# A change to a kernel

A Trainium2 kernel in Tile. Each change is traced through the code before it is run; then its result is given, and at the end why.

## The inputs

From the reference program:

~~~python
D_MODEL = 1024
BATCH = 1
SEQ = 512
DEPTH = 1
ROPE_THETA = 500000.0
POS_OFFSET_MAX = 4096
MLA_HEADS = 8
MLA_NOPE = 64
MLA_ROPE = 32
MLA_V = 64
Q_LORA = 256
KV_LORA = 128
ATTN_QBLOCK = 128
MOBA_HEADS = 8
MOBA_HD = 64
MOBA_ROT = MOBA_HD // 4
MOBA_BLOCK = 256
MOBA_TOPK = 3
MOBA_QCHUNK = 128
MIX_WIDTH = MLA_HEADS * MLA_V + MOBA_HEADS * MOBA_HD
IN_COLS = Q_LORA + KV_LORA + MLA_ROPE + 3 * MOBA_HEADS * MOBA_HD
N_EXPERTS = 32
MOE_TOPK = 4
D_FF = 1024
SWIGLU_LIMIT = 7.0
SWIGLU_ALPHA = 1.702
MOE_BLOCK = 128
DN_ALPHA = (2.0 * DEPTH) ** 0.25
DN_BETA = (8.0 * DEPTH) ** -0.25
kernel_name = 'hymba_mla_moba_gptoss_deepnorm'
~~~

The reference program's inputs, by name, type and shape:

~~~text
x: float32 [1, 512, 1024]
positions: int32 [1, 512]
w_in: float32 [1, 1024, 1952]
q_a_norm: float32 [1, 256]
w_q_b: float32 [1, 256, 768]
kv_a_norm: float32 [1, 128]
w_kv_b: float32 [1, 128, 1024]
w_o: float32 [1, 1024, 1024]
ln1_g: float32 [1, 1024]
ln1_b: float32 [1, 1024]
w_router: float32 [1, 1024, 32]
b_router: float32 [1, 32]
w_gate: float32 [1, 32, 1024, 1024]
b_gate: float32 [1, 32, 1024]
w_up: float32 [1, 32, 1024, 1024]
b_up: float32 [1, 32, 1024]
w_down: float32 [1, 32, 1024, 1024]
b_down: float32 [1, 32, 1024]
ln2_g: float32 [1, 1024]
ln2_b: float32 [1, 1024]
~~~

## The kernel

This version passes the check below. Parts that the changes do not touch are left out, as marked.

~~~python
import math
from contextlib import ExitStack
import numpy as np
import concourse.bass as bass
import concourse.tile as tile
from concourse import mybir
from concourse._compat import with_exitstack
F32 = mybir.dt.float32
F32R = mybir.dt.float32r
BF16 = mybir.dt.bfloat16
I32 = mybir.dt.int32
AF = mybir.ActivationFunctionType
ALU = mybir.AluOpType
AX = mybir.AxisListType
PSUM = bass.MemoryType.PSUM
DRAM = bass.MemoryType.DRAM
P = 128
T = 512
NT = T // P
D = 1024
KD = D // P
E = 32
FF = 1024
DN_ALPHA = 2.0 ** 0.25
NLARGE = 16
NFIX = 2
NEG = -1.0e30
NBMAX = 64
NWARM = 32
RANK_OF_STEP = [0, 1]
for _i in range(NLARGE - 2):
    RANK_OF_STEP += [NLARGE + _i, 2 + _i]
RANK_OF_STEP += [E - 2, E - 1]
LARGE = [r < NLARGE for r in RANK_OF_STEP]
NXTRA = 9
XTRA0, XTRA1 = 10, 181
_C = {}
def _const_array():
    cols = []
    def put(name, a):
        a = np.asarray(a, np.float32)
        off = sum(c.shape[1] for c in cols)
        _C[name] = (off, a.shape[1])
        cols.append(a)
    p = np.arange(P)
    put("ident", np.eye(P))
    put("iota", np.tile(np.arange(T)[None, :], (P, 1)))
    ia = (500000.0 ** (-np.arange(0, 32, 2) / 32.0)).astype(np.float32)
    ib = (500000.0 ** (-np.arange(0, 16, 2) / 16.0)).astype(np.float32)
    put("invrow", np.tile(np.concatenate([ia, ib])[None, :], (P, 1)))
    put("invT", (np.where(p % 32 < 16, -1.0, 1.0) * ia[p % 16])[:, None])
    tb = np.zeros((P, 2 * NT), np.float32)
    tb[:, :NT] = p[:, None]
    tb[:, NT:] = (np.arange(NT) * P)[None, :]
    put("tokid", tb)
    key = (E - 1 - np.arange(E)).astype(np.float32)
    for i in range(NFIX):
        key[i] += 200000.0 + 50000.0 * (NFIX - i)
    put("keyrow", np.tile(key[None, :], (P, 1)))
    put("keycol", key[p % E][:, None])
    put("eid", (p % E)[:, None])
    seq = np.asarray(RANK_OF_STEP, np.float32)
    sb = np.full((P, 2 * E), -1.0, np.float32)
    sb[96:128, 0:E] = seq
    sb[0:32, E:] = seq
    sb[64:96, E:] = seq
    put("seqblk", sb)
    put("seqrow", np.tile(seq[None, :], (P, 1)))
    put("iodup", np.tile(np.concatenate([np.arange(64)] * 2 + [np.arange(64, 96)] * 4)[None, :], (P, 1)))
    pad = np.stack([T + p % 64, T + 64 + p % 32], 1)
    put("padrow", pad)
    put("padidx", np.stack([2 * pad[:, 0] + p // 64, 4 * pad[:, 1] + p // 32], 1))
    put("rowmul", np.tile(np.array([[2.0, 4.0]]), (P, 1)))
    put("j64", np.tile((64.0 * np.arange(8))[None, :], (P, 1)))
    return np.ascontiguousarray(np.concatenate(cols, 1))
CONST = _const_array()
def _const_bf16():
    import ml_dtypes
    p = np.arange(P)
    a = np.concatenate([np.eye(P), np.where(p[None, :] <= p[:, None], 0.0, NEG), p[:, None] < p[None, :],
                        np.ones((P, P))], 1)
    return np.ascontiguousarray(a.astype(ml_dtypes.bfloat16))
CONSTB = _const_bf16()
@with_exitstack
def kernel_body(ctx: ExitStack, tc: tile.TileContext, a: dict, out: bass.AP, dbg=None):
    nc = tc.nc
    dbg = dbg or {}
    V, S, G, PE = nc.vector, nc.scalar, nc.gpsimd, nc.tensor
    cp = ctx.enter_context(tc.tile_pool(name="cp", bufs=1))
    ring = ctx.enter_context(tc.tile_pool(name="ring", bufs=8))
    dr = ctx.enter_context(tc.tile_pool(name="dr", bufs=1, space=DRAM))
    def rtile(name, dt=F32):
        return ring.tile([P, 4096], dt, tag="ring", name=name)
    NW = CONST.shape[1]
    x1d = dr.tile([T, D], F32, name="x1d")
    accd = dr.tile([T + 96, D], F32, name="accd")
    accd2, accd4 = accd.rearrange("t (h d) -> (t h) d", h=2), accd.rearrange("t (h d) -> (t h) d", h=4)
    hq, hk = rtile("hq"), rtile("hk")
    hxh, hxl = rtile("hxh", F32R), rtile("hxl", F32R)
    hwk, hpt, hwv, hat = (rtile(n) for n in ("hwk", "hpt", "hwv", "hat"))
    def k8(ap):
        return ap.rearrange("p (k t) -> p k t", k=KD)
    xh, xl, xT, wQ, wK, wV, attnT, qmT, kmT = (k8(t_) for t_ in (hxh, hxl, hq, hat, hwk, hwv, hat, hq, hk))
    wA = hpt[:, 0:3328].rearrange("p (k c) -> p k c", k=KD)
    wqb = hwv[:, 0:2048].rearrange("p (k c) -> p k c", k=2)
    wkvb = hwv[:, 2048:3072]
    vml = hat[:, 2048:4096].rearrange("p (j t) -> p j t", j=4)
    wo = [t_.rearrange("p (k c) -> p k c", k=4) for t_ in (hwk, hwv)]
    PTb = [hpt[:, 1024 * i:1024 * i + 1024].rearrange("p (s c) -> p s c", s=2) for i in range(2)]
    pb0 = hpt[:, 2048:3072].rearrange("p (s c) -> p s c", s=2)
    cst = cp.tile([P, NW], F32, name="cst")
    def C(name):
        o, n = _C[name]
        return cst[:, o:o + n]
    post = cp.tile([P, NT], I32, name="post")
    gT = cp.tile([P, 3], F32, name="gT")
    cstb = cp.tile([P, 4, P], BF16, name="cstb")
    identb, cmaskb, ustrb, onesb = (cstb[:, i, :] for i in range(4))
    epst = cp.tile([P, 3], F32, name="epst")
    dumm = epst[:, 2:3]
    tokc = cp.tile([P, NT - 1, 3], BF16, name="tokc")
    ms = ctx.enter_context(tc.manual_schedule())
    posb_i = hk[:, 0:512].bitcast(I32)
    nc.sync.dma_start(wA[:, 0], a["wA"][:, 0])
    for ts_ in (slice(0, 256), slice(256, 512)):
        nc.sync.dma_start(xT[:, 0, ts_], a["xT"][:, 0, ts_])
    for c0, c1 in ((1, 2), (2, 4), (4, 6), (6, 8)):
# ... lines 128 to 142 left out
    pp = ctx.enter_context(tc.tile_pool(name="pp", bufs=8, space=PSUM))
    def bank(name):
        return pp.tile([P, 512], F32, tag="b", name=name)
    wsrc = cp.tile([P, P], BF16, name="wsrc")
# ... lines 147 to 150 left out
    pE = tc.alloc_tile_pool(name="pE", bufs=1, side="right")
    qkT = pE.tile([P, 8, T], F32, name="qkT")
    vmo = pE.tile([P, NT, 512], F32, name="vmo")
    pB = tc.alloc_tile_pool(name="pB", bufs=1)
    def wsplit(src, n, name):
        h = pB.tile([P, 512], F32R, tag="wh", name="h" + name, bufs=3)
        l = pB.tile([P, 512], F32R, tag="wl", name="l" + name, bufs=3)
        S.copy(h[:, 0:n], src)
        V.tensor_tensor(l[:, 0:n], src, h[:, 0:n].bitcast(F32), ALU.subtract)
        return h, l
    def proj_k(ps, k, h, l, n, ts_=range(NT)):
        for t in ts_:
            o = ps[t][:, 0:n]
            tt = slice(t * P, (t + 1) * P)
            PE.matmul(o, xh[:, k, tt], h[:, 0:n], start=(k == 0), stop=False)
            PE.matmul(o, xh[:, k, tt], l[:, 0:n], start=False, stop=False)
            PE.matmul(o, xl[:, k, tt], h[:, 0:n], start=False, stop=(k == KD - 1))
    INV2PI = 1.0 / (2.0 * math.pi)
    MAGIC = 12582912.0
# ... lines 170 to 184 left out
    cs = pB.tile([P, 2, NT, 24], F32, name="cs")
    posf = pB.tile([P, NT], F32, name="posf")
    ang = pB.tile([P, NT, 24], F32, name="ang")
    nb0 = pB.tile([P, NT, 24], F32, name="nb0")
    sins = []
    def trig():
        V.tensor_copy(posf, post)
        V.tensor_tensor(ang, posf.unsqueeze(2).to_broadcast([P, NT, 24]),
                        C("invrow").unsqueeze(1).to_broadcast([P, NT, 24]), ALU.mult)
        yield from sincos(ang, nb0, cs[:, 1], cs[:, 0])
        V.tensor_scalar(angT, posb_i, C("invT"), None, ALU.mult)
        yield from sincos(angT, nbT, sinT, cosT)
# ... lines 197 to 199 left out
    cosT = pB.tile([P, T], F32, name="cosT")
    pjA = [bank(f"pjA{t}") for t in range(NT)]
    tq = trig()
    for k in range(KD):
        if k == 0:
            h, l = wsplit(wA[:, k, :], 416, f"A{k}")
        for ts_ in (slice(0, 256), slice(256, 512)) if k == 0 else (slice(0, 512),):
            S.copy(xh[:, k, ts_], xT[:, k, ts_])
            V.tensor_tensor(xl[:, k, ts_], xT[:, k, ts_], xh[:, k, ts_].bitcast(F32), ALU.subtract)
# ... lines 209 to 211 left out
        if k >= 3:
            next(tq, None)
    prep_done = [False]
    class Proj:
        def __init__(self):
            self.pend = []
            self.spl = {}
            self.left = 3 * KD * 2
            self.steps = self.gen()
        def adv(self, n=1):
            for _ in range(n):
                next(self.steps, None)
        def split(self, g):
            if g >= 3 * KD or g in self.spl:
                return
            if g == 2 * KD:
                assert prep_done[0]
                nc.sync.dma_start(wV, a["wB"][2])
            w = (wQ, wK, wV)[g // KD]
            self.spl[g] = wsplit(w[:, g % KD, :], 512, f"s{g}")
# ... lines 232 to 254 left out
        def evac(self, ci, t, ps):
# ... lines 256 to 258 left out
            tok = pB.tile([P, 512], F32, tag="tok", name=f"tok{ci}_{t}", bufs=4)
            S.activation(tok, ps, AF.Copy, scale=0.125 if ci == 0 else 1.0)
            tv = tok.rearrange("p (h d) -> p h d", h=8)
            u = pB.tile([P, 8, 2, 8], F32, tag="ropu", name=f"ru{ci}_{t}")
            w_ = pB.tile([P, 8, 2, 8], F32, tag="ropw", name=f"rw{ci}_{t}")
# ... lines 264 to 271 left out
            def tr():
                pt = bank(f"ptok{ci}_{t}")
                for j in range(4):
                    PE.transpose(pt[:, j * P:(j + 1) * P], tok[:, j * P:(j + 1) * P], ident)
                V.tensor_copy(qkT[:, ci * 4:ci * 4 + 4, t * P:(t + 1) * P],
                              pt.rearrange("p (j q) -> p j q", j=4))
            self.pend.append(tr)
    pj = Proj()
    lat = pB.tile([P, NT, 416], F32, tag="lat", name="lat")
    latH = pB.tile([P, 3, T], F32R, name="latH")
    junk = pB.tile([P, 256], BF16, name="junk")
    ss = pB.tile([P, 2, NT], F32, name="ss")
    kro = pB.tile([P, NT, 4, 32], F32, name="kro")
    krt = pB.tile([P, 4, NT, 16], F32, name="krt")
    SC_A = 1.0 / math.sqrt(96.0)
    def squares(*ts_):
        for t in ts_:
            S.activation(junk[:, 0:256], pjA[t][:, 0:256], AF.Square, accum_out=ss[:, 0, t:t + 1])
            S.activation(junk[:, 0:128], pjA[t][:, 256:384], AF.Square, accum_out=ss[:, 1, t:t + 1])
# ... lines 291 to 325 left out
    def vsplit(src, tag, name):
        v = pB.tile([P, 2, 512], F32R, tag=tag, name=name)
        vs = v if len(src.shape) == 2 else v.rearrange("p s (k c) -> p s k c", k=2)
        S.copy(vs[:, 0], src)
        V.tensor_tensor(vs[:, 1], src, vs[:, 0].bitcast(F32), ALU.subtract)
        return vs
    def mm3(ps, hi, lo, h, l, first, last):
        PE.matmul(ps, hi, h, start=first, stop=False)
        PE.matmul(ps, hi, l, start=False, stop=False)
        PE.matmul(ps, lo, h, start=False, stop=last)
    pts = []
    for t in range(NT):
# ... lines 338 to 344 left out
    latL = pB.tile([P, 3, T], F32R, tag="lat", name="latL")
    vk = vsplit(wkvb[:, 0:512], "vw", "vk")
    for t in range(NT):
        ts_ = slice(t * P, (t + 1) * P)
        for j in (2, 0, 1):
            V.scalar_tensor_tensor(latL[:, j, ts_], pts[t][:, j * P:(j + 1) * P], gT[:, j:j + 1],
# ... lines 351 to 367 left out
    for h in range(8):
        if h % 2 == 0:
            vc = vq
        ps = bank(f"pqm{h}")
        cw = slice(h % 2 * P, h % 2 * P + P)
        for k in range(2):
            mm3(ps, vc[:, 0, k, cw], vc[:, 1, k, cw], latH[:, k, :], latL[:, k, :], k == 0, k == 1)
        if h % 2 == 0:
            j = h // 2 + 1
            vq = vsplit(wqb[:, :, 256 * j:256 * j + 256] if j < 4 else wkvb[:, 512:1024], ("pb", "vw")[j % 2], f"vq{j}")
        S.copy(qmT[0:64, h, :], ps[0:64])
        qrt = hpt[:, 512 * (h % 4):512 * (h % 4) + 512]
# ... lines 380 to 386 left out
    for t in range(NT):
        ps = bank(f"pvm{t}")
        ts_ = slice(t * P, (t + 1) * P)
        mm3(ps, latH[:, 2, ts_], latL[:, 2, ts_], vq[:, 0], vq[:, 1], True, True)
        S.copy(vml[:, t, :], ps)
# ... lines 392 to 394 left out
    class Unit:
        count = 0
        def __init__(self, pr, i, pool):
            self.pr, self.i, self.pool = pr, i, pool
            self.n = (i + 1) * P
            self.un = Unit.count
            Unit.count += 1
            self.tg = f"{pr}_{i}"
        def scores(self):
            pr, i, n, pool, tg = self.pr, self.i, self.n, self.pool, self.tg
            mla = pr < 4
            qs = slice(i * P, (i + 1) * P)
            self.sc = sc = [bank(f"sc{tg}_{s}") for s in range(2)]
            for s in range(2):
                lo = 64 * s
                if mla:
                    PE.matmul(sc[s][:, :n], qmT[0:96, 2 * pr + s, qs], kmT[0:96, 2 * pr + s, :n],
                              start=True, stop=False)
                else:
                    PE.matmul(sc[s][:, :n], qkT[lo:lo + 64, pr - 4, qs], qkT[lo:lo + 64, pr, :n],
                              start=True, stop=False)
            for s in range(2):
                PE.matmul(sc[s][:, i * P:n], identb, cmaskb, start=False, stop=True)
            nmrs = pool.tile([P, 4], F32, tag="nm", name="nm" + tg, bufs=3)
            self.nm, self.rs = nmrs[:, 0:2], nmrs[:, 2:4]
            self.pb = pb0 if self.un % 2 else pool.tile([P, 2, T], F32, tag="pb", name="pb" + tg)
# ... lines 421 to 425 left out
        def norm(self):
            n = self.n
            V.reciprocal(self.rs, self.rs)
            for s in range(2):
                V.tensor_scalar(self.pb[:, s, :n], self.pb[:, s, :n], self.rs[:, s:s + 1], None, ALU.mult)
        def trans(self):
            n, i = self.n, self.i
            self.PT = PTb[self.un % 2]
            for s in range(2):
                pt = bank(f"pt{self.tg}_{s}")
                for j in range(i + 1):
                    PE.transpose(pt[:, j * P:(j + 1) * P], self.pb[:, s, j * P:(j + 1) * P], ident)
                if s == 0:
                    V.tensor_copy(self.PT[:, s, 0:n], pt[:, 0:n])
                else:
                    S.copy(self.PT[:, s, 0:n], pt[:, 0:n])
        def av(self):
            pr, i = self.pr, self.i
            pv = bank("av" + self.tg)
            v, hh = (vml, pr) if pr < 4 else (vmo, pr - 4)
            for j in range(i + 1):
                for s in range(2):
                    c0 = (2 * hh + s) * 64
                    PE.matmul(pv[64 * s:64 * s + 64, 0:P], v[:, j, c0:c0 + 64],
                              self.PT[:, s, j * P:(j + 1) * P], start=(j == 0), stop=(j == i))
            S.copy(attnT[:, pr, i * P:(i + 1) * P], pv[:, 0:P])
    pipe = [None, None]
    def run_units(units, fill):
        for u in units:
            p1, p2_ = pipe
            u.scores()
            if p1 is not None:
                p1.trans()
            fill(u, 0)
            if p2_ is not None:
                p2_.av()
            u.norm()
            fill(u, 1)
            pipe[:] = [u, p1]
    seqB = [(pr, i) for i in range(NT) for pr in range(4)] + [(pr, 0) for pr in range(4, 8)]
    mixps = {}
    NSK = 3
    woHL = [t_[:, 0:1024 * NSK].rearrange("p (k c) -> p k c", k=NSK) for t_ in (hxh, hxl)]
    atHL = [t_[:, 1024 * NSK:1280 * NSK].rearrange("p (k c) -> p k c", k=NSK) for t_ in (hxh, hxl)]
    def mix_split():
        for dst, src in [((woHL[0][:, k, c:c + 512], woHL[1][:, k, c:c + 512]), wo[0][:, k, c:c + 512])
                         for k in range(NSK) for c in (0, 512)] + \
                [((atHL[0][:, k], atHL[1][:, k]), attnT[:, k, P:3 * P]) for k in range(NSK)]:
            S.copy(dst[0], src)
            G.tensor_tensor(dst[1], src, dst[0].bitcast(F32), ALU.subtract)
            yield
    msplit = mix_split()
    def mix(t, k):
# ... lines 479 to 481 left out
        for h in range(2):
            hs = slice(512 * h, 512 * h + 512)
            if k < NSK and t in (1, 2):
                aH, aL = (a_[:, k, (t - 1) * P:t * P] for a_ in atHL)
                mm3(ps[h], aH, aL, woHL[0][:, k, hs], woHL[1][:, k, hs], k == 0, False)
                continue
            PE.matmul(ps[h], attnT[:, k, t * P:(t + 1) * P], wo[k // 4][:, k % 4, hs], start=(k == 0),
# ... lines 489 to 492 left out
    def bfill(u, w):
        if u.pr >= 4 or u.i == 3:
            pj.adv(100)
            while pj.pend:
                pj.pend.pop(0)()
            next(msplit, None)
            if u.pr >= 4 and w and u.pr < 7:
                mix(0, u.pr - 4)
        else:
            pj.adv(1)
    run_units([Unit(pr, i, pB) for pr, i in seqB], bfill)
    pB.release()
    accp = ctx.enter_context(tc.tile_pool(name="accp", bufs=1))
    xtra = ctx.enter_context(tc.tile_pool(name="xtra", bufs=1))
    def xtile(name):
        return xtra.tile([P, 4096], F32, tag="x", name=name)
    acc = xtile("acc").rearrange("p (t d) -> p t d", t=NT)
    RT = accp.tile([P, NT, 5, E], BF16, name="RT")
    PG = accp.tile([P, NT, 2 * E], F32, name="PG")
    TTr = accp.tile([P, T], F32R, name="TT")
    TT = TTr.bitcast(F32)
    psel = accp.tile([96, E], BF16, name="psel")
    ordi = accp.tile([1, E], I32, name="ordi")
    nbi = accp.tile([1, 1], I32, name="nbi")
    cnt = accp.tile([P, E + 1], F32, name="cnt")
    rank = accp.tile([P, 1], F32, name="rank")
    capc = accp.tile([P, 1], F32, name="capc")
    nbc = accp.tile([P, 1], F32, name="nbc")
    b3 = accp.tile([96, 2, FF], BF16, name="b3")
    br = accp.tile([P, E], F32, name="br")
    tsn = accp.tile([P, NT, 2], F32, name="tsn")
    xgA = accp.tile([P, KD, 96], F32, name="xgA")
    v0 = accp.tile([P, 6], F32, name="v0")
    sel0 = accp.tile([96, 1], BF16, name="sel0")
    maskd = accp.tile([P, NT, 4, E], BF16, name="maskd")
    pg = accp.tile([P, NT, 4, E], F32, name="pg")
    p2 = tc.alloc_tile_pool(name="p2", bufs=1)
    lng = p2.tile([P, 2, D], F32, name="lng")
    wr = p2.tile([P, KD, E], F32, name="wr")
# ... lines 532 to 535 left out
    def ps_gu(name):
        return bank(name)
    def ps_tr(name):
        return bank(name).rearrange("p (a b) -> p a b", a=4)
    def ps_cb(name):
        return [bank(f"{name}c{c}") for c in range(2)]
    def mat64(ps, xt, w, sel, brow, rot=0, ks=range(KD), st=True):
        for k in ks:
            for c in range(2):
                hf = c ^ rot
                PE.matmul(ps[64 * c:64 * c + 64, :], xt[:, k, 0:64], w[k // 4][:, k % 4, hf * 512:(hf + 1) * 512],
                          start=(st and k == 0), stop=(k == KD - 1 and brow is None))
        if brow is not None and ks[-1] == KD - 1:
            for c in range(2):
                PE.matmul(ps[64 * c:64 * c + 64, :], sel.to_broadcast([96, 64]), brow[:, c * 512:(c + 1) * 512],
                          start=False, stop=True)
    def mat32(o, xt, w, sel, brow, ks=range(KD)):
        for k in ks:
            for c in range(4):
                PE.matmul(o[32 * c:32 * c + 32, :], xt[:, k, 64:96], w[k // 4][:, k % 4, c * 256:(c + 1) * 256],
                          start=(k == 0), stop=False)
        if ks[-1] == KD - 1:
            for c in range(4):
                PE.matmul(o[32 * c:32 * c + 32, :], sel.to_broadcast([96, 32]), brow[:, c * 256:(c + 1) * 256],
                          start=False, stop=True)
    def load_acc(t):
        nc.sync.dma_start(acc[:, t, :], a["x"][t * P:(t + 1) * P, :])
# ... lines 563 to 567 left out
    lnb = p2.tile([P, KD], F32, name="lnb")
# ... lines 569 to 571 left out
    def wtile(name):
        n = nslot[0]
        nslot[0] += 1
        if XTRA0 <= n <= XTRA1 and (n - XTRA0) % NXTRA == 0:
            return xtile(name)
        return rtile(name)
    def wload(src, e, name, nchunk=1, halves=(0, 1)):
        sv = src[e].rearrange("o (p k) f -> p (o k f)", p=P)
        ts = []
        for h in halves:
            w = wtile(f"{name}{h}")
            n = 4096 // nchunk
            for c in range(nchunk):
                nc.sync.dma_start(w[:, n * c:n * c + n], sv[:, 4096 * h + n * c:4096 * h + n * c + n])
            ts.append(w.rearrange("p (k f) -> p k f", k=4))
        return ts
    e0 = bass.ds(0, 1)
    early = [wload(a["w_gate"], e0, "wg0")]
    def load_u0():
        early.append(wload(a["w_up"], e0, "wu0"))
# ... lines 592 to 609 left out
    oh0 = p2.tile([P, NT - 1, 64], BF16, name="oh0")
    ohx = p2.tile([P, 32], F32, name="ohx")
    sel32 = p2.tile([P, E], F32, name="sel32")
    m0 = p2.tile([P, 1], BF16, name="m0")
# ... lines 614 to 616 left out
    def router_const():
        pb_ = bank("prc")
        for k in range(KD):
            PE.matmul(pb_[:, 0:E], lnb[:, k:k + 1].to_broadcast([P, P]), wr[:, k, :], start=(k == 0),
                      stop=(k == KD - 1))
        V.tensor_tensor(br, br, pb_[:, 0:E], ALU.add)
        V.tensor_scalar(sel32, iota[:, 0:E], C("eid"), None, ALU.is_equal)
    def gen_ln(t):
        z = acc[:, t, :]
        st = p2.tile([P, 2, 6], F32, tag="lnst", name=f"lnst{t}", bufs=2)
        mv = p2.tile([P, 2], F32, tag="lnmv", name=f"lnmv{t}", bufs=2)
        nb = p2.tile([P, 1], F32, tag="lnnb", name=f"lnnb{t}", bufs=2)
# ... lines 629 to 635 left out
        for h in range(2):
            hs = slice(512 * h, 512 * h + 512)
            V.scalar_tensor_tensor(z[:, hs], z[:, hs], mv[:, 0:1], lng[:, 0, hs], ALU.subtract, ALU.mult)
        V.reciprocal(nb, nb)
# ... lines 640 to 645 left out
        x1 = x1s[t] = p2.tile([P, D], F32, tag="x1", name=f"x1_{t}")
        for h in range(2):
            hs = slice(512 * h, 512 * h + 512)
            V.scalar_tensor_tensor(x1[:, hs], z[:, hs], nb, lng[:, 1, hs], ALU.mult, ALU.add)
        nc.sync.dma_start(x1d[t * P:(t + 1) * P, :], x1)
# ... lines 651 to 665 left out
        lg = p2.tile([P, E], F32, tag="lg", name=f"lg{t}")
# ... lines 667 to 669 left out
        mx = p2.tile([P, 8], F32, tag="mx8", name=f"mx8{t}")
        mi = p2.tile([P, 8], mybir.dt.uint32, tag="mi8", name=f"mi8{t}")
        tv = p2.tile([P, 4], F32, tag="tv", name=f"tv{t}")
        ts, nv0 = tsn[:, t, 0:1], tsn[:, t, 1:2]
        mif = p2.tile([P, 4], F32, tag="mif", name=f"mif{t}")
        eq = p2.tile([P, 4, E], F32, tag="eq", name=f"eq{t}")
# ... lines 676 to 695 left out
        for t2 in range(t):
            PE.matmul(ppx, onesb, maskd[:, t2, 0, :], start=False, stop=(t2 == t - 1))
        V.scalar_tensor_tensor(pg[:, t, 3, :], ppx, 1.0, maskd[:, t, 0, :], ALU.add, ALU.mult)
        if t < NT - 1:
# ... lines 700 to 704 left out
        if t < NT - 1:
            V.tensor_scalar(va, pos0, 64.0, 32.0, ALU.is_ge, ALU.mult)
            V.tensor_tensor(pos0, pos0, va, ALU.add)
        else:
            V.tensor_scalar(va, p0, 33.0, v0[:, 1:2], ALU.is_ge, ALU.mult)
            V.tensor_scalar(vb, p0, 0.5, 64.0, ALU.is_ge, ALU.mult)
# ... lines 711 to 720 left out
    wdv = a["w_down"][e0].rearrange("o (p k) f -> p (o k f)", p=P)
    e1 = bass.ds(1, 1)
    w64 = bank
    def ln(t, n=1):
        for _ in range(n):
            next(lns[t])
    def bias():
        next(bq, None)
    def load_acc23():
        load_acc(2)
        load_acc(3)
    FILL = {
# ... lines 733 to 743 left out
    def run_fill(fs):
        for f, *args_ in fs:
            f(*args_)
    def cfill(u, w):
        q = 2 * (u.pr - 4) + w
        run_fill(FILL[u.i, q])
    run_units([Unit(pr, i, p2) for i in range(1, NT) for pr in range(4, 8)], cfill)
    def gather_early():
# ... lines 752 to 756 left out
        i0 = p2.tile([64, 1], F32, name="i0")
        ii0 = p2.tile([64, 1], I32, name="ii0")
        V.tensor_reduce(i0, px0[0:64, 0:2], AX.X, ALU.add)
        V.tensor_copy(ii0, i0)
        xg = p2.tile([P, 2, T], F32, tag="pb", name="xg0").rearrange("p a b -> p (a b)")
        G.indirect_dma_start(out=xg[0:64], out_offset=None, in_=x1d[0:(NT - 1) * P, :],
                             in_offset=bass.IndirectOffsetOnAxis(ap=ii0, axis=0))
        V.tensor_copy(v0[:, 0:1], px0[:, 8:9])
        V.tensor_scalar(v0[:, 1:2], v0[:, 0:1], -64.0, 0.0, ALU.add, ALU.max)
        return xg
    def rows64(xg):
        xv = xg.rearrange("n (p k) -> n k p", k=KD)
        for h in range(2):
            pt = ps_tr(f"pxg0{h}")
            for j in range(4):
                PE.transpose(pt[:, j, 0:64], xv[0:64, 4 * h + j, :], ident[0:64, 0:64])
            if h == 0:
                S.copy(xgA[:, 0:4, 0:64], pt[:, :, 0:64])
            else:
                V.tensor_copy(xgA[:, 4:8, 0:64], pt[:, :, 0:64])
    u7, u6 = pipe
# ... lines 778 to 793 left out
        nc.sync.dma_start(dbg["attnT"], attnT)
    mix(3, 6)
    rows64(xg0)
    for h in range(2):
        hs = slice(512 * h, 512 * h + 512)
        ps = mixps[3][h]
        PE.matmul(ps, attnT[:, 7, 3 * P:4 * P], wo[1][:, 3, hs], start=False, stop=True)
        z = acc[:, 3, hs]
        V.scalar_tensor_tensor(z, z, DN_ALPHA, ps, ALU.mult, ALU.add)
        ln(3)
    next1 = [wload(a["w_gate"], e1, "wg1", halves=(0,))]
    V.tensor_scalar(sel0, C("eid")[0:96], 0.0, None, ALU.is_equal)
    pg0 = bank("pg0")
    def g64(*ks):
        mat64(pg0, xgA, early[0], sel0, b3[:, 0, :], ks=ks)
    ln(3, 2)
    S.activation(dumm, epst[:, 0:1], AF.Exp)
    G.tensor_copy(RT[:, :, 0, :], tk[:, 0:NT].unsqueeze(2).to_broadcast([P, NT, E]))
    G.tensor_copy(RT[:, :, 1, :], tk[:, NT:].unsqueeze(2).to_broadcast([P, NT, E]))
    g64(0, 1, 2)
    pu0 = bank("pu0")
    mat64(pu0, xgA, early[1], sel0, None, ks=range(0, 1))
    ln(3)
    next1[0] += wload(a["w_gate"], e1, "wg1", halves=(1,))
    g64(3)
    ln(3)
    g64(4)
    ln(3)
    g64(5)
    ln(3)
    g64(6)
    x3v = x1s[NT - 1].rearrange("n (p k) -> n k p", k=KD)
    px3 = shb[NT - 1]
    for k in range(KD):
        PE.matmul(px3[:, 32 * k:32 * k + 32], x3v[:, k, :], ohx, start=(k == 0), stop=(k == KD - 1))
    S.copy(xgA[:, :, 64:96], px3[:, 0:256].rearrange("p (k n) -> p k n", k=KD))
    g64(7)
    for _ in lns[3]:
        pass
    p2.release()
    pE.release()
    p3 = ctx.enter_context(tc.tile_pool(name="p3", bufs=1))
    xgB = p3.tile([P, KD, 96], F32, name="xgB")
    bd3 = p3.tile([96, D], F32R, name="bd3")
    def bdown_load():
        b = p3.tile([P, D], F32, tag="xg", name="bds")[0:E]
        nc.sync.dma_start(b, a["b_down"])
        return b
    def bdown_prep(b):
        S.copy(bd3[0:32], b)
        S.copy(bd3[64:96], b)
        V.tensor_tensor(bd3[32:64], b, bd3[0:32].bitcast(F32), ALU.subtract)
    def route_oh(n, posc, large):
        No = 256 if large else 128
        oh = p3.tile([P, NT, 256], BF16, tag="oh", name=f"oh{n}")
        V.tensor_tensor(oh[:, :, 0:No], C("iodup")[:, 0:No].unsqueeze(1).to_broadcast([P, NT, No]),
                        posc.to_broadcast([P, NT, No]), ALU.is_equal)
        return oh
    def route_tiles(n):
        xs = p3.tile([P, 2, 8], F32, tag="xs", name=f"xs{n}", bufs=3)
        ix = p3.tile([P, 2], F32, tag="ix", name=f"ix{n}", bufs=4)
        gt = p3.tile([P, 2], F32, tag="gt", name=f"gt{n}", bufs=4)
        ii = p3.tile([P, 1], I32, tag="ii", name=f"ii{n}", bufs=3)
        return xs, ix, gt, ii
    def route_mm(px, oh, rhs_t, large, lo, hi):
        for c in range(2 if large else 1):
            for t in range(NT):
                PE.matmul(px[:, 8 * c + lo:8 * c + hi], oh[:, t, 128 * c:128 * c + 128], rhs_t(t),
                          start=(t == 0), stop=(t == NT - 1))
    def gather(n, ii, ix, large):
        if large:
            V.tensor_copy(ii[0:64], ix[0:64, 0:1])
            V.tensor_copy(ii[64:P], ix[64:P, 1:2])
        else:
            V.tensor_copy(ii, ix[:, 0:1])
        xg = p3.tile([P, D], F32, tag="xg", name=f"xg{n}")
        G.indirect_dma_start(out=xg, out_offset=None, in_=x1d,
                             in_offset=bass.IndirectOffsetOnAxis(ap=ii, axis=0))
        return xg
    def route_info(n, oh, rhs_t, large):
        px = ps_tr(f"px{n}").rearrange("p a b -> p (a b)")
        route_mm(px, oh, rhs_t, large, 0, 5)
        nx = 2 if large else 1
        xs, ix, gt, ii = route_tiles(n)
        V.tensor_copy(xs[:, 0:nx, 0:5], px[:, 0:16].rearrange("p (a b) -> p a b", a=2)[:, 0:nx, 0:5])
        V.tensor_tensor(ix[:, 0:nx], xs[:, 0:nx, 0], xs[:, 0:nx, 1], ALU.add)
        V.tensor_reduce(gt[:, 0:nx], xs[:, 0:nx, 2:5], AX.X, ALU.add)
        return ii, ix, gt
    def route_tokens(n, oh):
        px = bank(f"pxt{n}")
        route_mm(px, oh, lambda t: RT[:, t, 0:2, n], True, 0, 2)
        xs, ix, gt, ii = route_tiles(n)
        V.tensor_copy(xs[:, :, 0:2], px[:, 0:16].rearrange("p (a b) -> p a b", a=2)[:, :, 0:2])
        V.tensor_tensor(ix, xs[:, :, 0], xs[:, :, 1], ALU.add)
        return xs, gather(n, ii, ix, True), ix, gt
    def route_gates(n, oh, xs, xg, ix, gt):
        px = bank(f"pxw{n}")
        route_mm(px, oh, lambda t: RT[:, t, 2:5, n], True, 2, 5)
        V.tensor_copy(xs[:, :, 2:5], px[:, 0:16].rearrange("p (a b) -> p a b", a=2)[:, :, 2:5])
        V.tensor_reduce(gt, xs[:, :, 2:5], AX.X, ALU.add)
        return xg, ix, gt
    def route(n, oh, rhs_t, large):
        ii, ix, gt = route_info(n, oh, rhs_t, large)
        return gather(n, ii, ix, large), ix, gt
    def route_pair(n, oh):
        px = bank(f"px{n}")
        for c in range(2):
            for t in range(NT):
                PE.matmul(px[:, 8 * c:8 * c + 5], oh[:, t, 128 * c:128 * c + 128], RT[:, t, :, n + c],
                          start=(t == 0), stop=(t == NT - 1))
        xs, ix, gt, ii = route_tiles(n)
        V.tensor_copy(xs[:, :, 0:5], px[:, 0:16].rearrange("p (a b) -> p a b", a=2)[:, :, 0:5])
        V.tensor_tensor(ix, xs[:, :, 0], xs[:, :, 1], ALU.add)
        V.tensor_reduce(gt, xs[:, :, 2:5], AX.X, ALU.add)
        V.tensor_copy(ii[0:64], ix[0:64, 0:1])
        V.tensor_copy(ii[64:128], ix[64:128, 1:2])
        xg = p3.tile([P, D], F32, tag="xg", name=f"xg{n}")
        G.indirect_dma_start(out=xg, out_offset=None, in_=x1d,
                             in_offset=bass.IndirectOffsetOnAxis(ap=ii, axis=0))
        return [(xg, ix[:, c:c + 1], gt[:, c:c + 1]) for c in range(2)]
    def load_x(n, xg, large):
        r0 = 64 if n == E - 1 else 0
        Cn = 96 if large else 64
        xgT = (xgA, xgB)[n % 2]
        xv = xg.rearrange("n (p k) -> n k p", k=KD)
        for h in range(2):
            pt = ps_tr(f"pxg{n}{h}")
            for j in range(4):
                PE.transpose(pt[:, j, 0:Cn], xv[r0:r0 + Cn, 4 * h + j, :], ident[r0:r0 + Cn, r0:r0 + Cn])
            S.copy(xgT[:, 4 * h:4 * h + 4, 0:Cn], pt[:, :, 0:Cn])
        return xgT
    def matd32(ps, ht, wd, ks):
        for k in ks:
            for c in range(4):
                PE.matmul(ps[32 * c:32 * c + 32, 0:256], ht[:, k, :], wd[k // 4][:, k % 4, c * 256:(c + 1) * 256],
                          start=(k == 0), stop=(k == KD - 1))
    def swi_g1(n, pgt, N):
        g = p3.tile([P, N], F32, tag=f"g{N}", name=f"g{n}")
        sg = p3.tile([P, 512], F32, tag="sg", name=f"sg{n}")[:, 0:N]
        V.tensor_scalar(g, pgt, 7.0, None, ALU.min)
        S.activation(sg, g, AF.Sigmoid, scale=1.702)
        return g, sg
    def swi_g2(g, sg):
        V.tensor_tensor(g, g, sg, ALU.mult)
    def swi_u(n, g, pup, N):
        u = p3.tile([P, 512], F32, tag="sg", name=f"u{n}") if N == 512 else \
            p3.tile([P, N], F32, tag=f"u{N}", name=f"u{n}")
        V.tensor_scalar(u, pup, 7.0, -7.0, ALU.min, ALU.max)
        V.scalar_tensor_tensor(u, u, 1.0, g, ALU.add, ALU.mult)
        return u
    def combine_single(n, t, yo, ix):
        cb = ps_cb(f"cs{n}_{t}")
        ohp = p3.tile([P, P], F32R, tag="ohz", name=f"ohs{n}_{t}")
        V.tensor_scalar(ohp, iota[:, t * P:(t + 1) * P], ix[:, 0:1], None, ALU.is_equal)
        for c in range(2):
            r = slice(64 * c, 64 * c + 64)
            for pi in range(2):
                PE.matmul(cb[c], ohp[r], yo[r, pi, :], start=(pi == 0), stop=(pi == 1))
        for c in range(2):
            av = acc[:, t, c * 512:(c + 1) * 512]
            V.tensor_tensor(av, av, cb[c], ALU.add)
    def emit_split(pd, gt, name):
        y = p3.tile([P, 2, 512], F32R, tag="gb", name=name)
        S.activation(y[:, 0, :], pd, AF.Copy, scale=gt[:, 0:1])
        V.scalar_tensor_tensor(y[:, 1, :], pd, gt[:, 0:1], y[:, 0, :].bitcast(F32), ALU.mult, ALU.subtract)
        return y
    def transpose_h(n, h):
        hT = p3.tile([P, KD, 64], F32, tag="hT", name=f"hT{n}")
        pt = ps_tr(f"pht{n}")
        for j in range(4):
            PE.transpose(pt[:, j, :], h[:, j * P:(j + 1) * P], ident)
        S.copy(hT.rearrange("p (c j) n -> p c j n", c=2), pt.rearrange("p j (c n) -> p c j n", c=2))
        return hT
    def transpose_h32(n, h32):
        hT3 = p3.tile([P, KD, 32], F32, tag="hT3", name=f"hT3{n}")
        pt = ps_tr(f"pht3{n}")
        for j in range(2):
            PE.transpose(pt[:, j, :], h32[:, j * P:(j + 1) * P], ident)
        S.copy(hT3.rearrange("p (q j) n -> p q j n", j=2),
               pt[:, 0:2, :].rearrange("p j (q n) -> p q j n", n=32))
        return hT3
    nop2 = lambda: None
    class Step:
        def __init__(self, n):
            self.n, self.large, self.sel = n, LARGE[n], psel[:, n:n + 1]
            self.wg = self.wu = self.wd = self.xt = self.ix = self.gt = self.y = None
        def gate0(self):
            self.pg = ps_gu(f"pg{self.n}")
            mat64(self.pg, self.xt, self.wg, self.sel, b3[:, 0, :], ks=range(0, 4))
        def gate1(self):
            if self.large:
                self.pgz = ps_gu(f"pgz{self.n}")
                mat32(self.pgz[:, 0:256], self.xt, self.wg, self.sel, b3[:, 0, :])
            mat64(self.pg, self.xt, self.wg, self.sel, b3[:, 0, :], ks=range(4, KD))
            if self.large:
                self.gz, sgz = swi_g1(f"z{self.n}", self.pgz[:, 0:256], 256)
                swi_g2(self.gz, sgz)
            self.g, sg = swi_g1(self.n, self.pg, 512)
            swi_g2(self.g, sg)
        def up(self):
            if self.large:
                puz = ps_gu(f"puz{self.n}")
                mat32(puz[:, 0:256], self.xt, self.wu, self.sel, b3[:, 1, :])
                self.h32 = swi_u(f"z{self.n}", self.gz, puz[:, 0:256], 256)
            pu = ps_gu(f"pu{self.n}")
            mat64(pu, self.xt, self.wu, self.sel, b3[:, 1, :])
            self.h = swi_u(self.n, self.g, pu, 512)
        def trans(self):
            self.hT = transpose_h(self.n, self.h)
            if self.large:
                self.hT3 = transpose_h32(self.n, self.h32)
        def down(self):
            self.pd = ps_gu(f"pd{self.n}")
            mat64(self.pd, self.hT, self.wd, None, None)
            if self.large:
                self.pd2 = ps_gu(f"pd2{self.n}")
                matd32(self.pd2, self.hT3, self.wd, range(KD))
        def emit(self):
            emit_rows(self, self.pd, self.pd2 if self.large else None)
        def store(self):
            nx = 2 if self.large else 1
            sx = p3.tile([P, 2], F32, tag="sx", name=f"sx{self.n}", bufs=2)
            si = p3.tile([P, 2], I32, tag="si", name=f"si{self.n}", bufs=2)
            c = slice(0, nx)
            V.tensor_tensor(sx[:, c], self.ix[:, c], C("padrow")[:, c], ALU.subtract)
            V.scalar_tensor_tensor(sx[:, c], self.gt[:, c], 0.0, sx[:, c], ALU.is_gt, ALU.mult)
            V.tensor_tensor(sx[:, c], sx[:, c], C("rowmul")[:, c], ALU.mult)
            V.tensor_tensor(si[:, c], sx[:, c], C("padidx")[:, c], ALU.add)
            for i, (dst, lo, hi) in enumerate(((accd2, 0, 512), (accd4, 512, 768))[0:nx]):
                G.indirect_dma_start(out=dst, out_offset=bass.IndirectOffsetOnAxis(ap=si[:, i:i + 1], axis=0),
                                     in_=self.y[:, lo:hi], in_offset=None, compute_op=ALU.add)
    def emit_rows(st, pd, pd2):
        st.y = p3.tile([P, 768], F32, tag="yr", name=f"y{st.n}", bufs=2)
        S.activation(st.y[:, 0:512], pd, AF.Copy, scale=st.gt[:, 0:1])
        if pd2 is not None:
            S.activation(st.y[:, 512:768], pd2[:, 0:256], AF.Copy, scale=st.gt[:, 1:2])
        st.store()
    def large_tail(st, g, gz, sgz, pu_, puz, ig, mid2, mid3, mid4, end):
# ... lines 1032 to 1047 left out
        mid4()
        st.ix, st.gt = ig[-2:]
        matd32(pd2, hT3, wd, range(4, KD))
        emit_rows(st, pd, pd2)
        end()
    def ov_mat(ps, xt, src, es, sel, brow):
        sv = src[es].rearrange("o (p k) f -> p (o k f)", p=P)
        w = [outb.rearrange("p (k f) -> p k f", k=4)] * 2
        for h in range(2):
            nc.sync.dma_start(outb, sv[:, 4096 * h:4096 * h + 4096])
            mat64(ps, xt, w, sel, brow, ks=range(4 * h, 4 * h + 4))
    def overflow(nv):
        tbd = dr.tile([NBMAX, P, 10], F32, name="tbd")
# ... lines 1061 to 1092 left out
        for t in range(NT):
# ... lines 1094 to 1096 left out
            for r in (0, 64):
                pb_ = ps_gu(f"ovb{t}{r}")
                PE.matmul(pb_[:, 0:NBMAX], TT[r:r + 32, t * P:(t + 1) * P], ind[r:r + 32], start=True, stop=True)
                if r == 0:
                    V.tensor_copy(tb[:, :, 4 + t], pb_[:, 0:NBMAX])
                else:
                    V.tensor_tensor(tb[:, :, 4 + t], tb[:, :, 4 + t], pb_[:, 0:NBMAX], ALU.add)
        nc.sync.dma_start(tbd.rearrange("b p f -> p b f"), tb)
        with tc.For_i(0, nv, 1) as i:
            row = p3.tile([P, 10], F32, name="ovrow")
            nc.sync.dma_start(row, tbd[bass.ds(i, 1)].rearrange("o p f -> p (o f)"))
            ei = p3.tile([1, 1], I32, name="ovei")
            V.tensor_copy(ei, row[0:1, 9:10])
            e = nc.sync.value_load(ei, min_val=0, max_val=E - 1)
            es = bass.ds(e, 1)
            sel = p3.tile([96, 1], BF16, name="ovsel")
            V.tensor_copy(sel, row[0:96, 8:9])
            rt = p3.tile([P, NT, 5], BF16, name="ovrt")
            gr_ = p3.tile([P, NT], F32, name="ovgr")
# ... lines 1116 to 1121 left out
            V.tensor_copy(rt[:, :, 4], gr_)
            xg, ix, gt = route(100, route_oh(100, row[:, 0:NT].unsqueeze(2), False), lambda t: rt[:, t, :], False)
            xt = load_x(100, xg, False)
            pg_ = ps_gu("ovpg")
            ov_mat(pg_, xt, a["w_gate"], es, sel, b3[:, 0, :])
# ... lines 1127 to 1132 left out
            ov_mat(pd, hT, a["w_down"], es, None, None)
            yo = emit_split(pd, gt, "yo")
            for t in range(NT):
                combine_single(100, t, yo, ix)
    wes = {}
    def wl(st, what):
        s = st.n
        if s not in wes:
            e = nc.sync.value_load(ordi[0:1, s:s + 1], min_val=0, max_val=E - 1)
            wes[s] = bass.ds(e, 1)
        setattr(st, what, wload(a["w_gate" if what == "wg" else "w_up" if what == "wu" else "w_down"],
                                wes[s], f"{what}{s}"))
    def load_last(st):
# ... lines 1146 to 1153 left out
        for h in range(2):
            for c0, c1 in ((0, 2048), (2048, 4096)) if h == 0 else ((0, 2048), (2048, 3072), (3072, 4096)):
                nc.sync.dma_start(ds[h][:, c0:c1], sv["w_down"][:, 4096 * h + c0:4096 * h + c1])
        st.wu, st.wd = ([t_.rearrange("p (k f) -> p k f", k=4) for t_ in ts] for ts in (us, ds))
        return tailbuf, outb
    def roh(s):
        return route_oh(s, PG[:, :, s:s + 1], LARGE[s])
    def rstep(s, oh):
        return route(s, oh, lambda t: RT[:, t, :, s], LARGE[s])
    bds = bdown_load()
    scr = xgB.rearrange("p a b -> p (a b)")
    scr_off = [0]
    def sct(n, rows=P):
        o = scr_off[0]
        scr_off[0] += n
        return scr[0:rows, o:o + n]
# ... lines 1170 to 1210 left out
    lp = p3.tile([P, 20], F32, name="lp")
# ... lines 1212 to 1231 left out
    def late_pe():
# ... lines 1233 to 1236 left out
        for t in range(NT):
            PE.matmul(pe[:, t:t + 1], ustrb, memb[:, t:t + 1], start=True, stop=(t == 0))
            for t2 in range(t):
                PE.matmul(pe[:, t:t + 1], onesb, memb[:, t2:t2 + 1], start=False, stop=(t2 == t - 1))
        for t in range(NT):
            PE.matmul(pe[:, 8:9], onesb, memb[:, t:t + 1], start=(t == 0), stop=(t == NT - 1))
# ... lines 1243 to 1253 left out
    def ln2_stats(t):
        st = p3.tile([P, 2, 6], F32, tag="lnst", name=f"lnst2{t}", bufs=2)
        mv = p3.tile([P, 2], F32, tag="lnmv", name=f"lnmv2{t}", bufs=4)
        nb = p3.tile([P, 2], F32, tag="lnnb", name=f"lnnb2{t}", bufs=4)
        for h in range(2):
            V.bn_stats(st[:, h, :], acc[:, t, h * 512:(h + 1) * 512])
        V.bn_aggr(mv, st)
        S.activation(nb[:, 0:1], mv[:, 1:2], AF.Sqrt, scale=1.0, bias=epst[:, 1:2])
        lnv[t] = mv, nb
    def ln2_apply(t, mode, later=None):
# ... lines 1264 to 1267 left out
        for h in range(2):
            hs = slice(512 * h, 512 * h + 512)
            o = outb[:, t * D + 512 * h:t * D + 512 * h + 512]
            z, ov = acc[:, t, hs], out[t * P:(t + 1) * P, hs]
# ... lines 1272 to 1283 left out
            def add(o=o, bb=bb, ov=ov):
                V.tensor_tensor(o, o, bb, ALU.add)
                nc.sync.dma_start(ov, o)
            later.append(add)
    def step_last(st, ixp, ylast):
        n, xt, sel, wg, wu, wd, ix, gt = st.n, st.xt, st.sel, st.wg, st.wu, st.wd, st.ix, st.gt
        sm = p3.tile([P, 256], F32, tag="u256", name="lsm")
        pavg, hfc, pm, mvl, mus, dl, sd, idf = (sm[:, o:o + w] for o, w in (
            (0, P), (128, 1), (129, 1), (130, 2), (132, 2), (134, 1), (135, 1), (136, 1)))
        idx = p3.tile([P, 1], I32, name="idx")
        stl = p3.tile([P, 6], F32, name="stl")
        ohl = p3.tile([P, NT, P], F32R, tag="ohz", name="ohl")
        V.tensor_scalar(ohl.rearrange("p a b -> p (a b)"), iota, ixp[:, 0:1], None, ALU.is_equal)
        def comb(t):
            cb = ps_cb(f"cl{t}")
            for c in range(2):
                r = slice(64 * c, 64 * c + 64)
                PE.matmul(cb[c], TTr[0:96, t * P:(t + 1) * P], bd3[:, c * 512:(c + 1) * 512], start=True, stop=False)
                for pi in range(2):
                    PE.matmul(cb[c], ohl[r, t, :], ylast[r, pi, :], start=False, stop=(pi == 1))
            for c in range(2):
                av = acc[:, t, c * 512:(c + 1) * 512]
                V.tensor_tensor(av, av, cb[c], ALU.add)
# ... lines 1307 to 1317 left out
        V.tensor_scalar(pavg, C("iodup")[:, 0:P], pm, 0.5, ALU.is_equal, ALU.mult)
        V.scalar_tensor_tensor(g, g, gt[:, 0:1], sg, ALU.mult, ALU.mult)
        S.copy(tailbuf[32:64, 0:2 * D], tailbuf[0:32, 0:2 * D])
        S.copy(tailbuf[64:128, 0:2 * D], tailbuf[0:64, 0:2 * D])
        def rows(ts):
            for t in ts:
                for c in range(2):
                    PE.matmul(pd[64 * c:64 * c + 64, :], ohf[:, t, :], acc[:, t, c * 512:(c + 1) * 512],
                              start=(t == 0), stop=False)
        later = []
        comb(2)
# ... lines 1329 to 1340 left out
        u = p3.tile([P, 512], F32, tag="sg", name=f"u{n}")
        hT = p3.tile([P, KD, 64], F32, tag="hT", name=f"hT{n}")
        hTv = hT.rearrange("p (c j) n -> p c j n", c=2)
        for i in range(2):
            v = slice(256 * i, 256 * i + 256)
            V.tensor_scalar(u[:, v], pu_[:, v], 7.0, -7.0, ALU.min, ALU.max)
            V.scalar_tensor_tensor(u[:, v], u[:, v], 1.0, g[:, v], ALU.add, ALU.mult)
        rows((3,))
        for i in range(2):
            pt = ps_tr(f"pht{n}{i}")
            for j in (2 * i, 2 * i + 1):
                PE.transpose(pt[:, j, :], u[:, j * P:(j + 1) * P], ident)
            js = slice(2 * i, 2 * i + 2)
            S.copy(hTv[:, :, js, :], pt[:, js, :].rearrange("p j (c n) -> p c j n", c=2))
        mat64(pd, hT, wd, None, None, 0, range(KD), False)
        ln2_stats(3)
        ln2_apply(2, "BB", later)
        for c in range(2):
            r = slice(64 * c, 64 * c + 64)
            S.copy(gl[r], gb2[r, :, c * 512:(c + 1) * 512])
        ln2_apply(3, "AA")
# ... lines 1362 to 1371 left out
        res = p3.tile([P, 512], F32, tag="g512", name="res")
        V.scalar_tensor_tensor(res, pd, mus[:, 0:1], gl[:, 0, :], ALU.subtract, ALU.mult)
        V.reciprocal(sd, sd)
        V.scalar_tensor_tensor(res, res, sd, gl[:, 1, :], ALU.mult, ALU.add)
        G.indirect_dma_start(out=outv, out_offset=bass.IndirectOffsetOnAxis(ap=idx, axis=0), in_=res, in_offset=None)
        S.copy(tailbuf[:, 3584:4096], pd)
        lasti.append(ix)
    lasti = []
    def redo(nv):
# ... lines 1381 to 1384 left out
        for t in range(NT):
            cb = ps_cb(f"cr{t}")
            for c in range(2):
                r = slice(64 * c, 64 * c + 64)
                PE.matmul(cb[c], oh[r, t * P:(t + 1) * P], zl[r], start=True, stop=True)
            for c in range(2):
# ... lines 1391 to 1397 left out
    ohf = p3.tile([P, NT, 64], F32, name="ohf")
# ... lines 1399 to 1401 left out
    def make_oh(n):
        if n < E - 2:
            ohs[n] = roh(n)
        elif n == E - 2:
            oh = ohs[n] = p3.tile([P, NT, 256], BF16, tag="oh", name=f"oh{n}")
            for c in range(2):
                V.tensor_tensor(oh[:, :, 128 * c:128 * c + 128],
                                C("iodup")[:, 0:128].unsqueeze(1).to_broadcast([P, NT, 128]),
                                PG[:, :, n + c:n + c + 1].to_broadcast([P, NT, 128]), ALU.is_equal)
            G.tensor_copy(ohf, oh[:, :, 128:192])
    def load_rows(n):
        if n < E:
            xg, steps[n].ix, steps[n].gt = routed.pop(n)
            steps[n].xt = load_x(n, xg, LARGE[n])
    def do_route(n):
        if n < E - 2:
            routed[n] = rstep(n, ohs.pop(n))
        elif n == E - 2:
            routed[n], routed[n + 1] = route_pair(n, ohs.pop(n))
# ... lines 1421 to 1427 left out
    def mid0():
        routed[1] = route_gates(1, oh1, *rt1)
        ohs[0] = roh(0)
    def mid30():
        ig0.extend(route_info(0, ohs.pop(0), lambda t: RT[:, t, :, 0], True))
        late_prep()
        make_oh(2)
    def ld0():
        load_rows(1)
        do_route(2)
# ... lines 1438 to 1440 left out
    mat64(pu_, xgA, st0.wu, sel0, b3[:, 1, :], ks=range(1, 2))
    bdown_prep(bds)
    rt1 = route_tokens(1, oh1)
    g, sg = swi_g1(0, pg0, 512)
# ... lines 1445 to 1458 left out
    for s in range(1, E - 1):
# ... lines 1460 to 1462 left out
        if s + 2 < E:
            wl(steps[s + 2], "wg")
            wl(nx, "wd")
        else:
            tailbuf, outb = load_last(nx)
            gb2 = tailbuf[:, 0:2048].rearrange("p (a d) -> p a d", a=2)
# ... lines 1469 to 1480 left out
        if s + 2 < E:
            st.emit()
        else:
            ylast = emit_split(st.pd, st.gt, "ylast")
    step_last(steps[E - 1], steps[E - 2].ix, ylast)
    nv = nc.values_load(nbi[0:1, 0:1], min_val=0, max_val=NBMAX)
    with tc.If(nv > 0):
        redo(nv)
def host_arrays(x, positions, w_in, q_a_norm, w_q_b, kv_a_norm, w_kv_b, w_o, ln1_g, ln1_b,
# ... lines 1490 to 1499 left out
    return {
# ... lines 1501 to 1506 left out
        "wA": f(wi[:, :, 0:416]),
        "wB": f(np.stack([wi[:, :, 416 + 512 * i:416 + 512 * (i + 1)] for i in range(3)])),
        "gT": f(np.concatenate([np.asarray(q_a_norm)[0].reshape(2, P).T, np.asarray(kv_a_norm)[0].reshape(1, P).T], 1)),
        "wqb": f(wqb),
# ... lines 1511 to 1522 left out
def kernel(**inputs):
# ... lines 1524 to 1526 left out
    arrs = host_arrays(**{k: np.asarray(v) for k, v in inputs.items()})
    nc = _bacc.Bacc("TRN2", target_bir_lowering=False, num_devices=1)
    aps = {k: nc.dram_tensor(k, v.shape, mybir.dt.from_np(v.dtype), kind="ExternalInput").ap()
           for k, v in arrs.items()}
    o = nc.dram_tensor("out_0_dram", (T, D), F32, kind="ExternalOutput").ap()
# ... lines 1532 to 1536 left out
~~~

## The check

Each version is built for the chip and then run in the instruction-level simulator with its race detector on. The run must end, and the outputs must be finite and agree with the reference within bounds. A version can fail by a data race, a semaphore race, a deadlock, NaN or inf, wrong values, a read of memory that it has not written, or a refusal by the build. The simulator fills memory that was never written with NaN and refuses most reads of bytes that still belong to an earlier tile. Tile gives a tile its slot at its first write; tiles of one tag take their slots in the order in which the code first writes them, while other ready work may be reordered; a deadlock over slots is found when the kernel is built.

## Change 1, to the kernel above

~~~diff
--- before.py
+++ after.py
@@ -70,6 +70,7 @@
     pad = np.stack([T + p % 64, T + 64 + p % 32], 1)
     put("padrow", pad)
     put("padidx", np.stack([2 * pad[:, 0] + p // 64, 4 * pad[:, 1] + p // 32], 1))
+    put("dup", 4.0 * T * np.stack([p >= 96, p >= 64], 1))
     put("rowmul", np.tile(np.array([[2.0, 4.0]]), (P, 1)))
     put("j64", np.tile((64.0 * np.arange(8))[None, :], (P, 1)))
     return np.ascontiguousarray(np.concatenate(cols, 1))
@@ -836,7 +837,9 @@
     xgB = p3.tile([P, KD, 96], F32, name="xgB")
     bd3 = p3.tile([96, D], F32R, name="bd3")
     def bdown_load():
-        b = p3.tile([P, D], F32, tag="xg", name="bds")[0:E]
+        b = p3.tile([P, D], F32, tag="xg", name="bds")
+        G.memset(b, 0.0)
+        b = b[0:E]
         nc.sync.dma_start(b, a["b_down"])
         return b
     def bdown_prep(b):
@@ -860,15 +863,23 @@
             for t in range(NT):
                 PE.matmul(px[:, 8 * c + lo:8 * c + hi], oh[:, t, 128 * c:128 * c + 128], rhs_t(t),
                           start=(t == 0), stop=(t == NT - 1))
-    def gather(n, ii, ix, large):
+    def gather(n, ii, ix, gt, large):
+        sk = p3.tile([P, 2], F32, tag="sk", name=f"sk{n}", bufs=2)
+        xg = p3.tile([P, D], F32, tag="xg", name=f"xg{n}")
+        if gt is not None:
+            w = slice(0, 2 if large else 1)
+            V.tensor_scalar(sk[:, w], gt[:, w], 0.0, 4.0 * T, ALU.is_le, ALU.mult)
+            V.tensor_tensor(sk[:, w], sk[:, w], ix[:, w], ALU.add)
+        else:
+            sk = ix
+        dup = C("dup")
         if large:
-            V.tensor_copy(ii[0:64], ix[0:64, 0:1])
-            V.tensor_copy(ii[64:P], ix[64:P, 1:2])
+            V.tensor_tensor(ii[0:64], sk[0:64, 0:1], dup[0:64, 0:1], ALU.add)
+            V.tensor_tensor(ii[64:P], sk[64:P, 1:2], dup[64:P, 0:1], ALU.add)
         else:
-            V.tensor_copy(ii, ix[:, 0:1])
-        xg = p3.tile([P, D], F32, tag="xg", name=f"xg{n}")
+            V.tensor_tensor(ii, sk[:, 0:1], dup[:, 1:2], ALU.add)
         G.indirect_dma_start(out=xg, out_offset=None, in_=x1d,
-                             in_offset=bass.IndirectOffsetOnAxis(ap=ii, axis=0))
+                             in_offset=bass.IndirectOffsetOnAxis(ap=ii, axis=0), bounds_check=T - 1, oob_is_err=False)
         return xg
     def route_info(n, oh, rhs_t, large):
         px = ps_tr(f"px{n}").rearrange("p a b -> p (a b)")
@@ -885,7 +896,7 @@
         xs, ix, gt, ii = route_tiles(n)
         V.tensor_copy(xs[:, :, 0:2], px[:, 0:16].rearrange("p (a b) -> p a b", a=2)[:, :, 0:2])
         V.tensor_tensor(ix, xs[:, :, 0], xs[:, :, 1], ALU.add)
-        return xs, gather(n, ii, ix, True), ix, gt
+        return xs, gather(n, ii, ix, None, True), ix, gt
     def route_gates(n, oh, xs, xg, ix, gt):
         px = bank(f"pxw{n}")
         route_mm(px, oh, lambda t: RT[:, t, 2:5, n], True, 2, 5)
@@ -894,7 +905,7 @@
         return xg, ix, gt
     def route(n, oh, rhs_t, large):
         ii, ix, gt = route_info(n, oh, rhs_t, large)
-        return gather(n, ii, ix, large), ix, gt
+        return gather(n, ii, ix, gt, large), ix, gt
     def route_pair(n, oh):
         px = bank(f"px{n}")
         for c in range(2):
~~~

### Trace

1. The diff, hunk by hunk.
- Hunk 1: new constant `dup`, shape [128, 2]. Column 0 is 2048.0 for p ≥ 96, column 1 is 2048.0 for p ≥ 64, else 0. `cst` grows by 2 columns; later offsets shift.
- Hunk 2: `bdown_load` memsets all 128 partitions of `bds` (pool p3, tag "xg", one slot) on GpSimd, then DMAs `b_down` into partitions 0:32.
- Hunk 3: `gather` gains `gt` and a tile `sk` (tag "sk", bufs=2). `ii` becomes a float sum written as I32. The indirect DMA into `xg` gains `bounds_check=T - 1, oob_is_err=False`.
- Hunk 4: `route_tokens` passes `gt=None`, large.
- Hunk 5: `route` passes `gt`.

2. Constants. `put` records each offset in `_C`, and `C(name)` reads it back; `NW = CONST.shape[1]` sizes `cst`. `4.0 * T * np.stack([p >= 96, p >= 64], 1)` is float times bool and gives [128, 2]. Growth is 8 bytes per partition for `cst` and two small `sk` slots. The lines that load `cst` are left out; the printed readers all go by name and follow the shift.

3. Memset and DMA on `bds`. `G.memset(b, 0.0)` has an SBUF target, legal for GpSimd. The DMA into `b[0:E]` is a second write to the same tile, which Tile tracks as write-after-write. `bdown_prep` reads only `b[0:32]`, which the DMA wrote. The slot is now taken at the memset, still the first write of tag "xg" in p3. `bdown_prep(bds)` stands before `rt1 = route_tokens(1, oh1)`, so `bds` is released before `xg1` needs the slot, and no cycle over slots forms.

4. Index arithmetic, legality. `V.tensor_tensor(ii[64:P], sk[64:P, 1:2], dup[64:P, 0:1], ALU.add)` has both SBUF inputs starting at partition 64; the other two adds start both at 0. The same-start condition for two SBUF inputs holds in all three. Values reach at most 511 + 2048 + 2048 = 4607, below 2^24, so the fp32 sum converts to I32 exactly. `gt[:, w]` is written in `route_info` by `V.tensor_reduce(gt[:, 0:nx], ...)` before `gather`, with `nx` equal to the width of `w`. With `gt=None` the allocated `sk` is never written or read, and `sk = ix` rebinds the name; whether the builder accepts an untouched tile or the two new keywords is not shown, and nothing rests on it.

5. Index values per call.
- `route_tokens(1, ...)`, large, no gate: p 0..63 get `ix[:,0]`, p 64..95 get `ix[:,1]`, both in 0..511 (an empty one-hot column sums to 0, so a padding slot reads token 0). p 96..127 get +2048 > 511 and are skipped.
- `route`, large step: p 0..95 get +2048 where `gt <= 0`, that is in every empty slot; p 96..127 are always skipped.
- `route`, small step: p 64..127 are always skipped; p 0..63 are skipped where the slot is empty.
- `route_pair` keeps its own unchecked gather and writes all 128 rows.

6. Steps in order. `RANK_OF_STEP` = [0, 1, 16, 2, 17, 3, ..., 29, 15, 30, 31], so `LARGE[1]` is true, `LARGE[2]` false (rank 16), `LARGE[3]` true (rank 2). The slot of tag "xg" passes `bds` → `xg1` → `xg2` → `xg3` → ... , one tile after another at the same address.

7. Who writes the rows that `load_x` reads? It runs `PE.transpose(pt[:, j, 0:Cn], xv[r0:r0 + Cn, 4 * h + j, :], ...)` with `Cn = 96 if large else 64`, whatever the token count.
- n = 1: reads rows 0:96 of `xg1`. Step 5 shows all 96 in range and gathered under the name `xg1`. This call closes.
- n = 2: `ld0` calls `do_route(2)`, then later `load_rows(2)` reads rows 0:64 of `xg2`. Rows with an empty slot were skipped by the gather. `gather` holds no other write to `xg`: the only memset is on `bds`.
- n = 3: reads rows 0:96 of `xg3`, again with empty slots skipped.

8. Do empty slots occur? 512 tokens × 4 experts = 2048 assignments over 32 experts, mean 64. Small steps hold the lower 16 ranks with capacity 64; large steps hold the upper ranks with capacity 96. Steps 2..29 go through `route`: 14 small and 14 large, 14 × 64 + 14 × 96 = 2240 slots, more than the 2048 assignments in total. At least 192 slots are therefore empty on any input, and the matching rows are skipped. The ranking lines (`prep_counts`, `prep_tables`) are left out; the count does not need them. Rank 16 at or under 63 tokens would make n = 2 the first case, otherwise n = 3 or n = 4.

9. What the skipped rows hold. Physically they keep the zeros of the `bds` memset or rows gathered for an earlier step, all finite. In terms of ownership they were last written as `bds`, `xg1` or another earlier tile of the tag, never as `xg{n}`. The transpose in `load_x` reads them through `xg{n}`. The check states that the simulator refuses most reads of bytes that still belong to an earlier tile, and this read fits that rule. One doubt stays: the out pattern of the gather names all 128 partitions (`out=xg`), and a simulator that marks ownership by the whole pattern would count skipped rows as written. The Trainium skill does not say how skipped rows are accounted.

10. Values, should the read be allowed. A stale row passes through gate, up and down matmuls as its own output partition, so it does not mix with other rows. `emit_rows` scales by `st.gt`, which is 0 for an empty slot; finite times 0 is 0. `store` multiplies `sx` by `gt > 0` and sends such rows to `padidx`, rows of `accd` from T upward. Rows 96:128 (large) and 64:128 (small) are not read by `load_x` for n < E − 1; n = 31 reads 64:128 of the `route_pair` tile, fully written. Numbers would match the reference, and the memset keeps NaN out.

11. Ordering. `sk`, `ii` and `xg` are ordinary tiles whose dependencies Tile tracks; the new Vector instructions sit between `route_info`'s reduce and the gather, in data order. No wait is removed, no semaphore or PSUM bank is touched. `sk` is released after the `ii` adds, so two slots suffice. In `overflow`, `route(100, ...)` has the same skipped rows, but it runs later and only when `nv > 0`.

12. Weighing. Races, slot deadlock and wrong values close in steps 3, 10 and 11. A build refusal over the untouched `sk1` or the new keywords is possible but unsupported by the printed lines. The fault that occurs on every schedule and input is the transpose in `load_x` reading rows of `xg{n}` that the bounds-checked gather skipped and that an earlier tile of tag "xg" last wrote. The forecast is a refused read of another tile's data, at the first routed step with an empty slot; a pass remains possible under the doubt of step 9.

Verdict before the run: it reads memory that it has not written, or goes out of bounds (chance of passing: 33 in 100).

### Result

The version passed the check. It also gave the right result on a Trainium2 chip.

## Why change 1 passed

A near version read memory that it had not written, or went out of bounds:

~~~text
RuntimeError: Attempt to read data for sbuf tensor gt2_2940 (id: 286) accessed memory that's potentially conflicting with
  - x1_3_2551 (line 647, id: 246)
~~~

From that version to this one:

~~~diff
--- before.py
+++ after.py
@@ -868,6 +868,7 @@
         xg = p3.tile([P, D], F32, tag="xg", name=f"xg{n}")
         if gt is not None:
-            V.tensor_scalar(sk, gt, 0.0, 4.0 * T, ALU.is_le, ALU.mult)
-            V.tensor_tensor(sk, sk, ix, ALU.add)
+            w = slice(0, 2 if large else 1)
+            V.tensor_scalar(sk[:, w], gt[:, w], 0.0, 4.0 * T, ALU.is_le, ALU.mult)
+            V.tensor_tensor(sk[:, w], sk[:, w], ix[:, w], ALU.add)
         else:
             sk = ix
~~~

The easiest place to break is the new read of `gt` and `ix` in `gather`. Both tiles are [P, 2], but `route_info` writes only `gt[:, 0:nx]` and `ix[:, 0:nx]`, with `nx = 2 if large else 1`. The line `w = slice(0, 2 if large else 1)` keeps the read to those columns, as `c = slice(0, nx)` already does in `store`.

The near version read the whole `gt`. Step 2 is the first small step (rank 16), so column 1 of `gt2` was unwritten. Its bytes likely last belonged to `x1_3` of the released pool `p2`, the pair the message names. The rule comes from the check and the message: most reads must cover only bytes written under that tile. On the chip that column would feed only an unused column of `sk` (not run).

The rows that the bounds check skips were not refused. The simulator likely counts the whole `out=xg` pattern as written. The values hold by the code. The `gt=None` gather fills rows 0:96 of the single "xg" slot with finite data. Later stale rows are scaled by a zero gate in `emit_rows`, and `store` sends them to `padidx` rows. The chip run, separately, gave the right result.

The trace in hindsight. Step 9 went wrong: "this read fits that rule". It assumed that ownership is recorded per row that lands, not per destination pattern. It named the opposite reading as a doubt, and step 12 still called the read "The fault that occurs on every schedule and input". The printed `out=xg` names all 128 partitions of the new tile, unlike `gt[:, 0:nx]`, which really names part of one. Step 10 had already found the values sound. An open question about the checker should not have decided the verdict, even with the 33 in 100 left for a pass.

Step 10's "the memset keeps NaN out" is overstated. By steps 5 and 7, the gather into `xg1` writes rows 0:96 first, and rows 96:128 are read only from the fully written `route_pair` tile (removal of the memset not run). Step 8's sums stand (2240 slots, at least 192 empty), but "otherwise n = 3 or n = 4" was not derived. Step 4 closed the real risk in one clause.

To carry over. When a change adds a read of a tile whose writer covers a variable slice such as `0:nx`, compare the read slice with the written slice for every caller, narrowest first. For rows that a bounds-checked gather skips under a full-tile destination, check that the stale contents are finite and masked; the simulator did not refuse such a read here.
